# A change to a kernel

A Trainium2 kernel in Tile for eight cores. Each change is traced through the code before it is run; then its result is given, and at the end why.

## The inputs

From the reference program:

~~~python
D_MODEL = 1024
BATCH = 1
SEQ = 512
DEPTH = 1
GRID_W = 64
N_META = 16
NA_HEADS = 8
NA_HEAD_DIM = 64
NA_WIN_ROWS = 8
NA_WIN_COLS = 16
DIFF_HEADS = 4
DIFF_HEAD_DIM = 64
NA_WIDTH = NA_HEADS * NA_HEAD_DIM
DIFF_WIDTH = DIFF_HEADS * 2 * DIFF_HEAD_DIM
N_BRANCH = 2
IN_SPLITS = (NA_WIDTH, NA_WIDTH, NA_WIDTH, DIFF_WIDTH, DIFF_WIDTH, DIFF_WIDTH, D_MODEL, D_MODEL)
IN_COLS = sum(IN_SPLITS)
D_FF = -(-(8 * D_MODEL) // (3 * 256)) * 256
Q_BLOCK = 128
ROPE_THETA = 10000.0
NORM_EPS = 1e-6
SUBLN_EPS = 1e-5
kernel_name = "hybrid_natten_diffattn_gated_block"
_drawn_inputs = setup_float32
def setup_float32(seed: int = 0) -> dict:
    key = jax.random.key(0)
    ks = jax.random.split(key, 20)
    f32 = jnp.float32
    def nrm(k, shape, scale):
        return jax.random.normal(k, shape, f32) * scale
    return {
        "x": nrm(ks[0], (BATCH, SEQ, D_MODEL), 1.0),
        "meta_tokens": nrm(ks[1], (N_META, D_MODEL), 1.0),
        "mix_norm": 1.0 + nrm(ks[2], (DEPTH, D_MODEL), 0.02),
        "w_in": nrm(ks[3], (DEPTH, D_MODEL, IN_COLS), D_MODEL ** -0.5),
        "na_rpb": nrm(ks[4], (DEPTH, NA_HEADS, 2 * NA_WIN_ROWS - 1, 2 * NA_WIN_COLS - 1), 0.1),
        "lambda_q1": nrm(ks[5], (DEPTH, DIFF_HEAD_DIM), 0.1),
        "lambda_k1": nrm(ks[6], (DEPTH, DIFF_HEAD_DIM), 0.1),
        "lambda_q2": nrm(ks[7], (DEPTH, DIFF_HEAD_DIM), 0.1),
        "lambda_k2": nrm(ks[8], (DEPTH, DIFF_HEAD_DIM), 0.1),
        "diff_subln": 1.0 + nrm(ks[9], (DEPTH, 2 * DIFF_HEAD_DIM), 0.02),
        "w_na_out": nrm(ks[10], (DEPTH, NA_WIDTH, D_MODEL), NA_WIDTH ** -0.5),
        "w_diff_out": nrm(ks[11], (DEPTH, DIFF_WIDTH, D_MODEL), DIFF_WIDTH ** -0.5),
        "w_o": nrm(ks[12], (DEPTH, D_MODEL, D_MODEL), D_MODEL ** -0.5),
        "ffn_norm": 1.0 + nrm(ks[13], (DEPTH, D_MODEL), 0.02),
        "w_gate": nrm(ks[14], (DEPTH, D_MODEL, D_FF), D_MODEL ** -0.5),
        "w_up": nrm(ks[15], (DEPTH, D_MODEL, D_FF), D_MODEL ** -0.5),
        "w_down": nrm(ks[16], (DEPTH, D_FF, D_MODEL), D_FF ** -0.5),
        "final_norm": 1.0 + nrm(ks[17], (D_MODEL,), 0.02),
    }
def setup_float32(seed=0):
    import zlib
    import numpy as np
    out = dict(_drawn_inputs(seed))
    spreads = {}
    factors = {'mix_norm': 3.299,
     'na_rpb': 8.0,
     'lambda_q1': 8.0,
     'lambda_k2': 3.286,
     'diff_subln': 5.661,
     'ffn_norm': 3.968,
     'final_norm': 2.868}
    for name, (base, spread) in spreads.items():
        noise = np.random.default_rng([zlib.crc32(name.encode()), seed]).standard_normal(out[name].shape)
        drawn = base * np.exp(spread * noise) if base else spread * noise
        out[name] = __import__('jax').numpy.asarray(drawn.astype(out[name].dtype))
    for name, factor in factors.items():
        out[name] = (out[name] * factor).astype(out[name].dtype)
    return out
def setup_inputs():
    return {k: jnp.asarray(v).astype(jnp.bfloat16) for k, v in setup_float32(0).items()}
~~~

## The kernel

This version passes the check below.

~~~python
import numpy as np
import ml_dtypes
import concourse.bass as bass
from concourse import mybir
BF = mybir.dt.bfloat16
FH = mybir.dt.float16
F32 = mybir.dt.float32
OP = mybir.AluOpType
AF = mybir.ActivationFunctionType
AX = mybir.AxisListType
COMPUTE = {mybir.EngineType.PE, mybir.EngineType.Activation, mybir.EngineType.DVE, mybir.EngineType.Pool, mybir.EngineType.SP}
GROUPS = [list(range(8))]
ALL = ("core_a", "core_b", "hbm")
PARTS = [(0, 16), (16, 32), (48, 16)]
BAND = [0, 1, 3, 4]
ORDER = """
pk0:P pmk:P pmn:P c16m:D pk1:P kNm:D pe0:P bias0:G bias2:D c16:D pcol:P bias1:D pe1:P rc:A uvk:D pdk:P kN:D qN:D pq:P kD:A sn1:P c16q:D uvq:D sn2:P
mn1:D pdq:P mn2:D en1:A v0:P qD:D en2:A nn1:D sd01:P cv0:A nn2:D sd11:P md01:D sn0:P tn2:P md11:D ed01:A v2:P mn0:D ed11:A cn2:D sd10:P cv2:D v3:P
en0:A md10:D nn0:D sd00:P ed10:A sn3:P cv3:D md00:D vm:P v1:P nd1:D cvm:A ed00:A mn3:D vo:P cv1:A nd0:D en3:A td1:P cvo:A nn3:D td0:P cd1:A tn3:P
cd0:A pgs:P tn0:P cn3:D tn1:P gall:A cn0:D po:P cn1:D pon:P osq:A od:A pss:P g1a:P maN0:D rs:D maN1:A pow:G g0a:P dg2:D prb:P g0b:P maD:D ra:G g1b:P
gt0:D th0:A napD:D napG:G tpx:P gt1:D pdf:P rg0:G xT:A th1:A pn0:P rg1:G pn1:P m20:D m10:D mm0:D pxa:P m21:D m11:D mm1:D pxb:P
"""
KIND = [0, 1, 1, 2]
def input_shard_spec():
    return {
        "na_rpb": (None, ALL, None, None),
        "w_gate": (None, None, ALL),
        "w_up": (None, None, ALL),
        "w_down": (None, ALL, None),
    }
def _consts():
    half = 32
    inv = 10000.0 ** (-np.arange(half, dtype=np.float64) / half)
    grid = 16 + np.arange(512).reshape(8, 8, 8).transpose(1, 0, 2).reshape(512)
    pos = np.concatenate([grid, np.arange(16)])
    ang = pos[None, :] * inv[:, None]
    c = np.concatenate([np.cos(ang)] * 4, 0)
    s = np.concatenate([np.sin(ang), -np.sin(ang)] * 2, 0)
    kk = np.stack([c, s], 1)
    g = 0.125 * kk[:, :, 0:512].reshape(128, 2, 64, 2, 4)
    ropeq = np.stack([g[:, :, :, e].reshape(128, 512) for e in range(2)], 0).reshape(256, 512)
    eye = np.eye(128)
    perm = np.zeros((128, 128))
    perm[np.arange(128), np.arange(128) ^ 32] = 1.0
    tabh = np.concatenate([eye, perm], 1).astype(np.float16)
    ropek = kk.reshape(128, 1056).astype(np.float16)
    p = 127 - np.arange(128)
    qq = 8 * (p // 64) + p % 8
    m = np.zeros((128, 2, 3, 32))
    for y, (j, b) in enumerate([(0, 0), (1, 8), (3, 32)]):
        qc = 16 * j + qq
        cs = np.clip(qc - 8, 0, 48)
        kc = b + np.arange(32)
        ok = (kc[None, :] >= cs[:, None]) & (kc[None, :] < cs[:, None] + 16)
        m[:, 0, y] = ok
        m[:, 1, y] = np.where(ok, 0.0, -1e30)
    tabb = np.concatenate([eye, eye[::-1], m.reshape(128, 192), np.tile(np.eye(32), (4, 4)), np.tile(np.eye(16), (8, 4))], 1).astype(ml_dtypes.bfloat16)
    return tabh, ropek, ropeq.astype(np.float16), tabb
def kernel(tc, ins, outs):
    nc = tc.nc
    pid = nc.sync.partition_id()
    par = pid % 2
    tabh_np, ropek_np, ropeq_np, tabb_np = _consts()
    tabh_d = nc.inline_tensor(tabh_np, name="tabh")
    ropek_d = nc.inline_tensor(ropek_np, name="ropek")
    ropeq_d = nc.inline_tensor(ropeq_np, name="ropeq")
    tabb_d = nc.inline_tensor(tabb_np, name="tabb")
    x = ins["x"][0]
    w_in = ins["w_in"][0].rearrange("(k p) c -> p k c", p=128)
    def kp(ap):
        return ap.rearrange("(k p) c -> p k c", p=128)
    with tc.sbuf_pool(name="main", bufs=1) as P, tc.tile_pool(name="scr", bufs=1, space=bass.MemoryType.DRAM) as D:
        hg = [P.tile([128, 4, 8, 64], FH, name=f"hg{h}") for h in range(2)]
        rb = P.tile([128, 8, 64], FH, name="rb")
        rg = [P.tile([128, 8, 64], FH, name=f"rg{i}") for i in range(2)]
        ra = P.tile([128, 8, 64], FH, name="ra")
        xh = [P.tile([128, 8, 8, T], FH, name=f"xh{p}") for p, (o, T) in enumerate(PARTS)]
        r2 = P.tile([128, 8, 64], FH, name="r2")
        yr = [P.tile([128, 8, 8, T], BF, name=f"yr{p}") for p, (o, T) in enumerate(PARTS)]
        oa = [P.tile([4 * T, 8, 256], BF, name=f"oa{p}") for p, (o, T) in enumerate(PARTS)]
        tabb = P.tile([128, 640], BF, name="tabb_s")
        xl = P.tile([64, 1024], BF, name="xl")
        xl2 = P.tile([64, 1024], BF, name="xl2")
        xm = P.tile([16, 1024], BF, name="xm")
        gv = P.tile([17, 128], BF, name="gv")
        z = P.tile([16, 64], BF, name="z")
        zd = D.tile([16, 64], BF, name="zd")
        tabh = P.tile([128, 256], FH, name="tabh_s")
        ropek = P.tile([128, 2, 528], FH, name="ropek_s")
        ropeq = P.tile([128, 2, 256], FH, name="ropeq_s")
        wn = P.tile([128, 8, 128], BF, name="wn")
        wk = P.tile([128, 8, 128], BF, name="wk")
        wq = P.tile([128, 8, 128], BF, name="wq")
        wv = P.tile([128, 8, 192], BF, name="wv")
        wga = P.tile([128, 8, 256], BF, name="wga")
        bz = P.tile([128, 8, 64], BF, name="bz")
        lamv = P.tile([128, 4, 64], BF, name="lamv")
        wna = P.tile([128, 4, 1024], BF, name="wna")
        wdf = P.tile([128, 4, 1024], BF, name="wdf")
        wo = P.tile([128, 8, 1024], BF, name="wo")
        wg = P.tile([128, 8, 352], BF, name="wg")
        wu = P.tile([128, 8, 352], BF, name="wu")
        wd = P.tile([128, 3, 1024], BF, name="wd")
        hd = (pid // 2) * 128
        xr = x.rearrange("(r c) d -> r c d", r=8)
        nc.gpsimd.memset(z[:], 0.0)
        dum = P.tile([128, 1], F32, name="dum")
        nc.vector.memset(dum[:], 0.0)
        nc.scalar.activation(dum[:], dum[:], AF.Exp)
        nc.sync.dma_start(out=xl[:], in_=xr[:, bass.ds(pid * 8, 8), :])
        nc.scalar.dma_start(out=tabb[:], in_=tabb_d[:, :])
        nc.scalar.dma_start(out=gv[0:8], in_=ins["mix_norm"][0].rearrange("(k p) -> k p", p=128))
        nc.scalar.dma_start(out=xm[:], in_=ins["meta_tokens"][:, :])
        nc.scalar.dma_start(out=tabh[:], in_=tabh_d[:, :])
        nc.gpsimd.dma_start(out=z[0:15, 16:47], in_=ins["na_rpb"][0, 0])
        for i, n in enumerate(["lambda_q1", "lambda_q2", "lambda_k1", "lambda_k2"]):
            nc.gpsimd.dma_start(out=lamv[:, i, :], in_=ins[n][0:1, :].to_broadcast([128, 64]))
        nc.sync.dma_start(out=wn[:, :, 0:64], in_=w_in[:, :, bass.ds(pid * 64, 64)])
        nc.sync.dma_start(out=wn[:, :, 64:128], in_=w_in[:, :, bass.ds(pid * 64 + 512, 64)])
        nc.sync.dma_start(out=zd[:], in_=z[:])
        nc.sync.dma_start(out=wk[:], in_=w_in[:, :, bass.ds(hd + 2048, 128)])
        zap = zd[:]
        for a in range(2):
            src = bass.AP(tensor=zap.tensor, offset=zap.offset + 8 * a, ap=[[64, 8], [1, 8], [1, 512]])
            nc.sync.dma_start(out=bz[64 * a:64 * a + 64].rearrange("p a b -> p (a b)"), in_=src)
        grow = {T: P.tile([4 * T, 256], BF, name=f"grow{T}") for T in (16, 32)}
        def late_loads():
            nc.sync.dma_start(out=ropek[:].rearrange("p a t -> p (a t)"), in_=ropek_d[:, :])
            nc.sync.dma_start(out=wq[:], in_=w_in[:, :, bass.ds(hd + 1536, 128)])
            nc.sync.dma_start(out=ropeq[:].rearrange("p a t -> p (a t)"), in_=ropeq_d[bass.ds(par * 128, 128), :])
            nc.sync.dma_start(out=wv[:, :, 64:192], in_=w_in[:, :, bass.ds(hd + 2560, 128)])
            nc.sync.dma_start(out=wv[:, :, 0:64], in_=w_in[:, :, bass.ds(pid * 64 + 1024, 64)])
            nc.sync.dma_start(out=gv[16:17], in_=ins["diff_subln"][0:1, :])
            nc.sync.dma_start(out=gv[8:16], in_=ins["ffn_norm"][0].rearrange("(k p) -> k p", p=128))
            nc.sync.dma_start(out=wga[:], in_=w_in[:, :, bass.ds(pid * 256 + 3072, 256)])
            nc.sync.dma_start(out=xl2[:], in_=x[bass.ds(pid * 64, 64), :])
            nc.sync.dma_start(out=wdf[:], in_=kp(ins["w_diff_out"][0]))
            nc.sync.dma_start(out=wna[:], in_=kp(ins["w_na_out"][0]))
            nc.sync.dma_start(out=wo[:, 0:8:2], in_=kp(ins["w_o"][0])[:, 0:8:2])
            nc.sync.dma_start(out=wo[:, 1:8:2], in_=kp(ins["w_o"][0])[:, 1:8:2])
        def loads_after_gate1():
            nc.sync.dma_start(out=wg[:], in_=kp(ins["w_gate"][0]))
            nc.sync.dma_start(out=wu[:], in_=kp(ins["w_up"][0]))
        def loads_after_merge():
            nc.sync.dma_start(out=wd[:, 0:2], in_=kp(ins["w_down"][0][0:256]))
            nc.sync.dma_start(out=wd[0:96, 2], in_=ins["w_down"][0][256:352])
            for T in (16, 32):
                for q in range(4):
                    nc.sync.dma_start(out=grow[T][T * q:T * q + T], in_=ins["final_norm"][256 * q:256 * q + 256].rearrange("(o d) -> o d", o=1).to_broadcast([T, 256]))
        identb = tabb[:, 0:128]
        flip = tabb[:, 128:256]
        mask = tabb[:, 256:448].rearrange("p (a y c) -> p a y c", a=2, y=3)
        identh = tabh[:, 0:128]
        permh = tabh[:, 128:256]
        mhalf = P.tile([128, 2], F32, name="mhalf")
        nc.vector.memset(mhalf[:], -0.5)
        onesb = P.tile([128, 512], BF, name="onesb")
        nc.vector.memset(onesb[:], 1.0)
        onesh = P.tile([128, 128], FH, name="onesh")
        nc.vector.memset(onesh[:], 1.0)
        pn = [P.tile([128, 384], FH, name=f"pn{t}") for t in range(4)]
        pa = [P.tile([128, 640], FH, name=f"pa{t}") for t in range(2)]
        vtm = P.tile([128, 192], FH, name="vtm")
        nc.gpsimd.memset(vtm[:], 0.0)
        for t in range(4):
            nc.gpsimd.memset(pn[t][:, 272:384], 0.0)
        for t in range(2):
            nc.gpsimd.memset(pa[t][:, 528:640], 0.0)
        vn = P.tile([128, 6, 64], FH, name="vn")
        va = P.tile([128, 4, 192], FH, name="va")
        mg = [P.tile([128, 8, 64], FH, name=f"mg{i}") for i in range(2)]
        ma = P.tile([128, 8, 64], FH, name="ma")
        hl = P.tile([128, 8, 64], FH, name="hl")
        hm = P.tile([128, 8, 16], FH, name="hm")
        qN = P.tile([64, 512], FH, name="qN")
        kN = P.tile([64, 528], FH, name="kN")
        qD = P.tile([128, 256], FH, name="qD")
        kD = P.tile([128, 528], FH, name="kD")
        xT = P.tile([128, 8, 64], BF, name="xT")
        x1 = [P.tile([128, 8, T], BF, name=f"x1{p}") for p, (o, T) in enumerate(PARTS)]
        xg = [P.tile([128, 8, T], FH, name=f"xg{p}") for p, (o, T) in enumerate(PARTS)]
        rall = P.tile([64, 2], F32, name="rall")
        nc.vector.memset(rall[:], 1.0)
        nlam = P.tile([128, 1], F32, name="nlam")
        gall = P.tile([128, 17], F32, name="gall")
        gmix = P.tile([128, 8], FH, name="gmix")
        fold = {T: P.tile([4 * T, 4 * T], F32, name=f"fold{T}") for T in (16, 32)}
        nc.gpsimd.tensor_copy(fold[32][:], tabb[:, 448:576])
        nc.gpsimd.tensor_copy(fold[16][:], tabb[0:64, 576:640])
        shared = [hg[0], hg[1], rb, ra, rg[0], rg[1], r2] + xh + yr + oa
        with tc.collective(replica_groups=GROUPS, sems=16, shared_outs=[t[:] for t in shared]) as cc:
            def flat(ap):
                n = len(ap.shape)
                return ap if n == 3 else ap.rearrange("p s a f -> p s (a f)")
            def gather(i, dst, src, pat="R p f -> S p R f"):
                inc = cc.remote_dma_broadcast_einops(dst, src, remote_sem=cc.sems[i], repeat=pat)
                cc.wait_inc(cc.sems[i], inc, acquire=[dst])
            def a2a(i, dst, src):
                inc = cc.remote_dma_broadcast_einops(flat(dst), flat(src), remote_sem=cc.sems[i], rearrange="R P S F -> S P R F")
                cc.wait_inc(cc.sems[i], inc, acquire=[dst])
            with tc.manual_schedule(engines=COMPUTE), tc.psum_pool(name="ps1", bufs=4) as PS, tc.sbuf_pool(name="w1", bufs=2) as W:
                warm = PS.tile([128, 512], F32, tag="sd", name="warm", bufs=2)
                def dummy(n):
                    for i in range(n):
                        nc.tensor.matmul(warm[:], onesb[:, 0:128], onesb[:], start=True, stop=True)
                ppar = nc.tensor.partition_id() % 2
                vpar = nc.vector.partition_id() % 2
                dummy(4)
                pgm = PS.tile([128, 8], BF, tag="mm", name="pgm")
                nc.tensor.transpose(pgm[:], gv[0:8, :], identb[0:8, 0:8])
                nc.vector.tensor_copy(gmix[:], pgm[:])
                dummy(2)
                tp = PS.tile([128, 8, 64], BF, tag="mm", name="tp")
                for k in range(8):
                    nc.tensor.transpose(tp[:, k, :], xl[:, 128 * k:128 * k + 128], identb[0:64, 0:64])
                dummy(6)
                for h in range(2):
                    sl = slice(4 * h, 4 * h + 4)
                    nc.vector.tensor_tensor(hl[:, sl], tp[:, sl], gmix[:, sl].unsqueeze(2).to_broadcast([128, 4, 64]), OP.mult)
                    gather(h, hg[h][:], hl[:, sl], "R p k f -> S p k R f")
                junk = W.tile([64, 1024], BF, tag="junk", name="junk")
                nc.scalar.activation(junk[:], xl[:], AF.Square, accum_out=rall[:, 0:1])
                junk2 = W.tile([16, 1024], BF, tag="junk", name="junk2")
                nc.scalar.activation(junk2[:], xm[:], AF.Square, accum_out=rall[0:16, 1:2])
                nc.vector.tensor_scalar(rall[:], rall[:], 1.0 / 1024, 1e-6, OP.mult, OP.add)
                nc.gpsimd.tensor_tensor(rall[:], rall[:], mhalf[0:64], OP.pow)
                dgl = W.tile([64, 80], FH, tag="dg", name="dgl")
                nc.vector.tensor_scalar(dgl[:, 0:64], identh[0:64, 0:64], rall[:, 0:1], None, OP.mult)
                nc.vector.tensor_scalar(dgl[:, 64:80], identh[0:64, 0:16], rall[:, 1:2], None, OP.mult)
                prl = PS.tile([128, 80], F32, tag="mm", name="prl")
                nc.tensor.matmul(prl[:], onesh[0:64, :], dgl[:], start=True, stop=True)
                rl = P.tile([128, 80], FH, name="rl")
                nc.vector.tensor_copy(rl[:], prl[:])
                gather(2, rb[:], rl[:, 0:64])
                nc.vector.tensor_copy(ropek[0:1, 0, 0:1], rl[0:1, 0:1])
                late_loads()
                rm = rl[:, 64:80]
                tpm = PS.tile([128, 8, 16], BF, tag="mm", name="tpm")
                for k in range(8):
                    nc.tensor.transpose(tpm[:, k, :], xm[:, 128 * k:128 * k + 128], identb[0:16, 0:16])
                nc.vector.tensor_tensor(hm[:], tpm[:], gmix[:].unsqueeze(2).to_broadcast([128, 8, 16]), OP.mult)
                def hs(k, a=slice(0, 8), c=slice(0, 64)):
                    return hg[k // 4][:, k % 4, a, c]
                def lambdas():
                    lprod = W.tile([128, 2, 64], F32, tag="lp", name="lprod")
                    lsum = W.tile([128, 2], F32, tag="ls", name="lsum")
                    nc.vector.tensor_tensor(lprod[:], lamv[:, 0:2, :], lamv[:, 2:4, :], OP.mult)
                    nc.vector.reduce_sum(lsum[:], lprod[:], axis=AX.X)
                    nc.scalar.activation(lsum[:], lsum[:], AF.Exp)
                    nc.vector.tensor_tensor(nlam[:], lsum[:, 1:2], lsum[:, 0:1], OP.subtract)
                    nc.vector.tensor_scalar(nlam[:], nlam[:], -0.2, None, OP.add)
                lambdas()
                bt = P.tile([128, 3, 4, 8, 8], BF, name="bt")
                def bias(y, eng):
                    o = [16, 8, 0][y]
                    bv = bt[:, y].rearrange("p b r c -> p r b c")
                    mv = [mask[:, i, y].rearrange("p (b c) -> p b c", b=4).unsqueeze(1).to_broadcast([128, 8, 4, 8]) for i in range(2)]
                    eng.tensor_tensor(bv, bz[:, :, o:o + 32].rearrange("p r (b c) -> p r b c", b=4), mv[0], OP.mult)
                    eng.tensor_tensor(bv, bv, mv[1], OP.add)
                rbf = rb[:].rearrange("p r c -> p (r c)")
                rbq = rb[:].rearrange("p b (r c) -> p (b r) c", c=8)
                e0 = identh[:, 0:1]
                st = {}
                ops = {}
                rc = W.tile([128, 8], F32, tag="rc", name="rc")
                c16 = W.tile([128, 528], FH, tag="c16", name="c16")
                uvk = W.tile([128, 2, 528], FH, tag="uvk", name="uvk")
                c16q = W.tile([128, 256], FH, tag="c16q", name="c16q")
                uvq = W.tile([128, 2, 256], FH, tag="uvq", name="uvq")
                ptn = P.tile([128, 4, 3, 128], FH, name="ptn")
                ptd = P.tile([128, 5, 2, 128], FH, name="ptd")
                osq = W.tile([128, 256], BF, tag="osq", name="osq")
                od = W.tile([128, 256], F32, tag="od", name="od")
                rs = W.tile([128, 2], F32, tag="rs", name="rs")
                dg2 = W.tile([128, 2, 128], FH, tag="dg2", name="dg2")
                def op(f):
                    ops[f.__name__] = f
                    return f
                def copy(e, out, in_, scale=None):
                    if scale is None:
                        (nc.scalar.copy if e == "A" else nc.vector.tensor_copy)(out, in_)
                    elif e == "A":
                        nc.scalar.activation(out, in_, AF.Copy, scale=scale)
                    else:
                        nc.vector.tensor_scalar(out, in_, scale, None, OP.mult)
                def psum(shape, dtype, name, tag="mm"):
                    st[name] = PS.tile(shape, dtype, tag=tag, name=name, bufs=2 if tag == "sd" else 4)
                    return st[name]
                def small(name):
                    return W.tile([128, 1], F32, tag=name, name=name, bufs=8)
                def proj(out, w, lo, hi):
                    for k in range(lo, hi):
                        nc.tensor.matmul(out, w[:, k, :], hs(k), start=k == 0, stop=k == 7)
                def meta(out, w):
                    for k in range(8):
                        nc.tensor.matmul(out, w[:, k, :], hm[:, k, :], start=k == 0, stop=k == 7)
                ops["pe0"] = lambda e: proj(psum([128, 512], F32, "pe")[:], wn, 0, 4)
                ops["pe1"] = lambda e: proj(st["pe"][:], wn, 4, 8)
                ops["pmn"] = lambda e: meta(psum([128, 16], F32, "pmn")[:], wn)
                ops["pk0"] = lambda e: proj(psum([128, 512], F32, "pk")[:], wk, 0, 4)
                ops["pk1"] = lambda e: proj(st["pk"][:], wk, 4, 8)
                ops["pmk"] = lambda e: meta(psum([128, 16], F32, "pmk")[:], wk)
                @op
                def pcol(e):
                    t = psum([128, 8], F32, "pcol", "sd")
                    for i in range(7):
                        nc.tensor.matmul(t[:, i:i + 1], rb[:, i:i + 2, :].rearrange("p a b -> p (a b)"), e0, start=True, stop=True)
                    nc.tensor.matmul(t[0:16, 7:8], rm, e0, start=True, stop=True)
                @op
                def rc_(e):
                    copy(e, rc[:, 0:7], st["pcol"][:, 0:7])
                    copy(e, rc[0:16, 7:8], st["pcol"][0:16, 7:8])
                ops["rc"] = rc_
                ops["qN"] = lambda e: nc.vector.scalar_tensor_tensor(qN[:], st["pe"][0:64], 0.125, rbf[0:64], OP.mult, OP.mult)
                ops["kN"] = lambda e: nc.vector.tensor_tensor(kN[:, 0:512], st["pe"][64:128], rbf[64:128], OP.mult)
                ops["kNm"] = lambda e: nc.vector.tensor_tensor(kN[:, 512:528], st["pmn"][64:128], rm[64:128], OP.mult)
                for y in range(3):
                    ops[f"bias{y}"] = lambda e, y=y: bias(y, nc.vector if e == "D" else nc.gpsimd)
                ops["c16"] = lambda e: nc.vector.tensor_tensor(c16[:, 0:512], st["pk"][:], rbf, OP.mult)
                ops["c16m"] = lambda e: nc.vector.tensor_tensor(c16[:, 512:528], st["pmk"][:], rm, OP.mult)
                ops["uvk"] = lambda e: nc.vector.tensor_tensor(uvk[:], ropek[:], c16[:].unsqueeze(1).to_broadcast([128, 2, 528]), OP.mult)
                @op
                def pdk(e):
                    t = psum([128, 1024], F32, "pdk", "sd")
                    for i, m in enumerate((identh, permh)):
                        nc.tensor.matmul(t[:, 0:512], m, uvk[:, i, 0:512], start=i == 0, stop=i == 1)
                    for i, m in enumerate((identh, permh)):
                        nc.tensor.matmul(t[:, 512:528], m, uvk[:, i, 512:528], start=i == 0, stop=i == 1)
                ops["kD"] = lambda e: copy(e, kD[:], st["pdk"][:, 0:528])
                @op
                def pq(e):
                    t = psum([128, 256], F32, "pq")
                    for k in range(8):
                        nc.tensor.matmul(t[:], wq[:, k, :], hg[k // 4][:, k % 4].rearrange("p b (r c) -> p (b r) c", c=8)[:, :, bass.ds(ppar * 4, 4)], start=k == 0, stop=k == 7)
                ops["c16q"] = lambda e: nc.vector.tensor_tensor(c16q[:].rearrange("p (g c) -> p g c", c=4), st["pq"][:].rearrange("p (g c) -> p g c", c=4), rbq[:, :, bass.ds(vpar * 4, 4)], OP.mult)
                ops["uvq"] = lambda e: nc.vector.tensor_tensor(uvq[:], ropeq[:], c16q[:].unsqueeze(1).to_broadcast([128, 2, 256]), OP.mult)
                @op
                def pdq(e):
                    t = psum([128, 256], F32, "pdq")
                    for i, m in enumerate((identh, permh)):
                        nc.tensor.matmul(t[:], m, uvq[:, i, :], start=i == 0, stop=i == 1)
                ops["qD"] = lambda e: copy(e, qD[:], st["pdq"][:])
                def sn(j):
                    s = psum([128, 272], F32, f"sn{j}")
                    lhs = qN[:, 128 * j:128 * j + 128]
                    nc.tensor.matmul(s[:, 0:256], lhs, kN[:, 64 * BAND[j]:64 * BAND[j] + 256], start=True, stop=False)
                    nc.tensor.matmul(s[:, 0:256], flip, bt[:, KIND[j]].rearrange("p b r c -> p (b r c)"), start=False, stop=True)
                    nc.tensor.matmul(s[:, 256:272], lhs, kN[:, 512:528], start=True, stop=True)
                def rowmax(n, w):
                    nm = st["m" + n] = small("nm")
                    nc.vector.tensor_reduce(nm[:], st["s" + n][:, 0:w], AX.X, OP.max, negate=True)
                def expo(n, w, p):
                    sm = st["z" + n] = small("sm")
                    nc.scalar.activation(p[:, 0:w], st["s" + n][:, 0:w], AF.Exp, bias=st["m" + n][:], accum_out=sm[:])
                def nn(j):
                    sm = st[f"zn{j}"]
                    nc.vector.reciprocal(sm[:], sm[:])
                    nc.vector.tensor_scalar(pn[j][:, 0:272], pn[j][:, 0:272], sm[:], None, OP.mult)
                def tn(j):
                    t = psum([128, 3, 128], FH, f"tn{j}")
                    for kb in range(3):
                        nc.tensor.transpose(t[:, kb, :], pn[j][:, 128 * kb:128 * kb + 128], identh)
                for j in range(4):
                    ops[f"sn{j}"] = lambda e, j=j: sn(j)
                    ops[f"mn{j}"] = lambda e, j=j: rowmax(f"n{j}", 272)
                    ops[f"en{j}"] = lambda e, j=j: expo(f"n{j}", 272, pn[j])
                    ops[f"nn{j}"] = lambda e, j=j: nn(j)
                    ops[f"tn{j}"] = lambda e, j=j: tn(j)
                    ops[f"cn{j}"] = lambda e, j=j: copy(e, ptn[:, j], st[f"tn{j}"][:])
                def sd(t, c):
                    lo = 64 * c
                    s = psum([128, 1024], F32, f"sd{t}{c}", "sd")
                    qs = qD[lo:lo + 64, 128 * t:128 * t + 128]
                    nc.tensor.matmul(s[:, 0:512], qs, kD[lo:lo + 64, 0:512], start=True, stop=True)
                    nc.tensor.matmul(s[:, 512:528], qs, kD[lo:lo + 64, 512:528], start=True, stop=True)
                def ed(t, c):
                    p = st["p", t, c] = W.tile([128, 528], FH, tag=f"pc{c}", name="pc")
                    expo(f"d{t}{c}", 528, p)
                def nd(t):
                    s0, s1 = st[f"zd{t}0"], st[f"zd{t}1"]
                    p0, p1 = st["p", t, 0], st["p", t, 1]
                    nc.vector.reciprocal(s0[:], s0[:])
                    nc.vector.reciprocal(s1[:], s1[:])
                    nc.vector.tensor_scalar(p0[:], p0[:], s0[:], None, OP.mult)
                    nc.vector.tensor_tensor(s1[:], s1[:], nlam[:], OP.mult)
                    nc.vector.scalar_tensor_tensor(pa[t][:, 0:528], p1[:], s1[:], p0[:], OP.mult, OP.add)
                def td(t):
                    tpp = psum([128, 5, 128], FH, f"td{t}", "sd")
                    for kb in range(5):
                        nc.tensor.transpose(tpp[:, kb, :], pa[t][:, 128 * kb:128 * kb + 128], identh)
                for t in range(2):
                    for c in range(2):
                        ops[f"sd{t}{c}"] = lambda e, t=t, c=c: sd(t, c)
                        ops[f"md{t}{c}"] = lambda e, t=t, c=c: rowmax(f"d{t}{c}", 528)
                        ops[f"ed{t}{c}"] = lambda e, t=t, c=c: ed(t, c)
                    ops[f"nd{t}"] = lambda e, t=t: nd(t)
                    ops[f"td{t}"] = lambda e, t=t: td(t)
                    ops[f"cd{t}"] = lambda e, t=t: copy(e, ptd[:, :, t, :], st[f"td{t}"][:])
                def ht(k, i):
                    return hs(k, slice(i, i + 2)).rearrange("p a b -> p (a b)")
                def v(i):
                    t = psum([128, 192], F32, f"v{i}")
                    for k in range(8):
                        nc.tensor.matmul(t[:], ht(k, 2 * i), wv[:, k, :], start=k == 0, stop=k == 7)
                for i in range(4):
                    ops[f"v{i}"] = lambda e, i=i: v(i)
                    ops[f"cv{i}"] = lambda e, i=i: copy(e, va[:, i, :], st[f"v{i}"][:], rc[:, 2 * i:2 * i + 1])
                @op
                def vm(e):
                    t = psum([16, 192], F32, "vm")
                    for k in range(8):
                        nc.tensor.matmul(t[:], hm[:, k, :], wv[:, k, :], start=k == 0, stop=k == 7)
                ops["cvm"] = lambda e: copy(e, vtm[0:16, :], st["vm"][:], rc[0:16, 7:8])
                @op
                def vo(e):
                    t = psum([128, 3, 64], F32, "vo")
                    for i in range(3):
                        for k in range(8):
                            nc.tensor.matmul(t[:, i, :], ht(k, 2 * i + 1), wv[:, k, 0:64], start=k == 0, stop=k == 7)
                @op
                def cvo(e):
                    for i in range(3):
                        copy(e, vn[:, 2 * i + 1, :], st["vo"][:, i, :], rc[:, 2 * i + 1:2 * i + 2])
                ops["pgs"] = lambda e: nc.tensor.transpose(psum([128, 17], BF, "pgs")[:], gv[:], identb[0:17, 0:17])
                ops["gall"] = lambda e: copy(e, gall[:], st["pgs"][:])
                @op
                def po(e):
                    t = psum([128, 256], F32, "po")
                    for kb in range(5):
                        nc.tensor.matmul(t[:], va[:, kb, 64:192] if kb < 4 else vtm[:, 64:192], ptd[:, kb].rearrange("p t q -> p (t q)"), start=kb == 0, stop=kb == 4)
                ops["osq"] = lambda e: nc.scalar.activation(osq[:], st["po"][:], AF.Square)
                ops["od"] = lambda e: copy(e, od[:], st["po"][:], gall[:, 16:17])
                @op
                def pss(e):
                    t = psum([128, 2], F32, "pss")
                    for i in range(2):
                        nc.tensor.matmul(t[:, i:i + 1], osq[:, 128 * i:128 * i + 128], onesb[:, 0:1], start=True, stop=True)
                ops["rs"] = lambda e: nc.vector.tensor_scalar(rs[:], st["pss"][:], 1.0 / 128, 1e-5, OP.mult, OP.add)
                ops["pow"] = lambda e: nc.gpsimd.tensor_tensor(rs[:], rs[:], mhalf[:], OP.pow)
                ops["dg2"] = lambda e: [nc.vector.tensor_scalar(dg2[:, i, :], identh, rs[:, i:i + 1], 0.8, OP.mult, OP.mult) for i in range(2)]
                ops["prb"] = lambda e: nc.tensor.matmul(psum([128, 256], F32, "prb")[:], onesh[:], dg2[:].rearrange("p a b -> p (a b)"), start=True, stop=True)
                ops["maD"] = lambda e: nc.vector.tensor_tensor(ma[:, :, 0:32].rearrange("p s (b c) -> p b s c", c=4), od[:].rearrange("p (b s c) -> p b s c", b=8, c=4),
                                                               st["prb"][:].rearrange("p (b s c) -> p b s c", b=8, c=4), OP.mult)
                @op
                def pon(e):
                    t = psum([64, 8, 64], F32, "pon")
                    for j in range(4):
                        for kb in range(3):
                            i = BAND[j] + 2 * kb
                            lhs = vtm[:, 0:64] if kb == 2 else va[:, i // 2, 0:64] if i % 2 == 0 else vn[:, i, :]
                            nc.tensor.matmul(t[:, 2 * j:2 * j + 2].rearrange("p s c -> p (s c)"), lhs, ptn[:, j, kb, :], start=kb == 0, stop=kb == 2)
                for u in range(2):
                    ops[f"maN{u}"] = lambda e, u=u: copy(e, ma[64 * u:64 * u + 64, :, 32:64].rearrange("p s (b c) -> p b s c", c=4),
                                                         st["pon"][:].rearrange("p b (s c) -> p b s c", c=8)[:, :, :, 4 * u:4 * u + 4])
                ops["ra"] = lambda e: a2a(3, ra[:], ma[:])
                for i in range(2):
                    ops[f"g{i}a"] = lambda e, i=i: proj(psum([128, 512], F32, f"g{i}")[:], wga[:, :, 128 * i:128 * i + 128], 0, 4)
                    ops[f"g{i}b"] = lambda e, i=i: proj(st[f"g{i}"][:], wga[:, :, 128 * i:128 * i + 128], 4, 8)
                def gt(i):
                    t = st["gt", i] = W.tile([128, 512], F32, tag="gt", name="gt")
                    nc.vector.tensor_tensor(t[:], st[f"g{i}"][:], rbf, OP.mult)
                def th(i):
                    for u in range(2):
                        nc.scalar.activation(mg[i][:, :, 32 * u:32 * u + 32].rearrange("p s (b c) -> p b s c", c=4),
                                             st["gt", i][:].rearrange("p (b s c) -> p b s c", b=8, c=8)[:, :, :, 4 * u:4 * u + 4], AF.Tanh, scale=0.5)
                def rg_(i):
                    a2a(4 + i, rg[i][:], mg[i][:])
                    if i == 1:
                        nc.gpsimd.tensor_copy(wg[0:1, 0, 0:1], mg[1][0:1, 7, 63:64])
                        loads_after_gate1()
                for i in range(2):
                    ops[f"gt{i}"] = lambda e, i=i: gt(i)
                    ops[f"th{i}"] = lambda e, i=i: th(i)
                    ops[f"rg{i}"] = lambda e, i=i: rg_(i)
                @op
                def tpx(e):
                    t = psum([128, 8, 64], BF, "tpx")
                    for k in range(8):
                        nc.tensor.transpose(t[:, k, :], xl2[:, 128 * k:128 * k + 128], identb[0:64, 0:64])
                ops["xT"] = lambda e: copy(e, xT[:], st["tpx"][:])
                nap = P.tile([128, 4, 64], FH, name="nap")
                m2, m1, mm = [[W.tile([128, 4, 64], d, tag=f"{n}{g}", name=f"{n}{g}") for g in range(2)] for n, d in (("mb", F32), ("mc", F32), ("mm", BF))]
                def nap_(u, eng):
                    for e in range(2):
                        eng(nap[64 * e:64 * e + 64, :, 32 * u:32 * u + 32], ra[64 * u:64 * u + 64, e::2, 32:64])
                ops["napD"] = lambda e: nap_(0, nc.vector.tensor_copy)
                ops["napG"] = lambda e: nap_(1, nc.gpsimd.tensor_copy)
                @op
                def pdf(e):
                    t = psum([128, 8, 64], F32, "pdf")
                    for d in range(8):
                        for k in range(4):
                            nc.tensor.matmul(t[:, d, :], wdf[:, k, 128 * d:128 * d + 128], ra[:, 2 * k:2 * k + 2, 0:32], start=k == 0, stop=k == 3)
                def pna(g):
                    t = psum([128, 4, 64], F32, f"pn{g}")
                    for d in range(4):
                        for k in range(4):
                            c = 256 * d + 128 * g
                            nc.tensor.matmul(t[:, d, :], wna[:, k, c:c + 128], nap[:, k, :], start=k == 0, stop=k == 3)
                for g in range(2):
                    ops[f"pn{g}"] = lambda e, g=g: pna(g)
                    ops[f"m2{g}"] = lambda e, g=g: nc.vector.scalar_tensor_tensor(m2[g][:], rg[g][:, 4:8], 1.0, st["pdf"][:, g::2], OP.add, OP.mult)
                    ops[f"m1{g}"] = lambda e, g=g: nc.vector.scalar_tensor_tensor(m1[g][:], rg[g][:, 0:4], 1.0, st[f"pn{g}"][:], OP.add, OP.mult)
                    ops[f"mm{g}"] = lambda e, g=g: nc.vector.tensor_tensor(mm[g][:], m1[g][:], m2[g][:], OP.add)
                def px(kg):
                    t = psum([128, 8, 64], F32, "px") if kg == 0 else st["px"]
                    for d in range(8):
                        for k in range(4):
                            nc.tensor.matmul(t[:, d, :], wo[:, 2 * k + kg, 128 * d:128 * d + 128], mm[kg][:, k, :].rearrange("p (h b c) -> p b h c", h=2, c=4),
                                             start=kg == 0 and k == 0 and d == 0, stop=kg == 1 and k == 3 and d == 7, skip_group_check=True)
                ops["pxa"] = lambda e: px(0)
                ops["pxb"] = lambda e: px(1)
                for step in ORDER.split():
                    name, e = step.split(":")
                    ops[name](e)
                px = st["px"]
                dummy(8)
                xsq = W.tile([128, 8, 64], BF, tag="xsq", name="xsq")
                for p, (o, T) in enumerate(PARTS):
                    sl = slice(o, o + T)
                    nc.vector.scalar_tensor_tensor(x1[p][:], px[:, :, sl], 0.5, xT[:, :, sl], OP.mult, OP.add)
                    nc.vector.tensor_tensor(xg[p][:], x1[p][:], gall[:, 8:16].unsqueeze(2).to_broadcast([128, 8, T]), OP.mult)
                    nc.scalar.activation(xsq[:, :, sl], x1[p][:], AF.Square)
                    if p == 0:
                        gather(6, xh[0][:], xg[0][:], "R p k f -> S p R k f")
                        nc.gpsimd.tensor_copy(wd[0:1, 0, 0:1], xg[0][0:1, 0, 0:1])
                        loads_after_merge()
                pr = PS.tile([64, 1], F32, tag="mm", name="pr")
                for k in range(8):
                    nc.tensor.matmul(pr[:], xsq[:, k, :], onesb[:, 0:1], start=k == 0, stop=k == 7)
                rx = W.tile([64, 1], F32, tag="rx", name="rx")
                nc.vector.tensor_scalar(rx[:], pr[:], 1.0 / 1024, 1e-6, OP.mult, OP.add)
                nc.gpsimd.tensor_tensor(rx[:], rx[:], mhalf[0:64, 0:1], OP.pow)
                dummy(4)
                dg3 = W.tile([64, 64], FH, tag="dg3", name="dg3")
                nc.vector.tensor_scalar(dg3[:], identh[0:64, 0:64], rx[:], None, OP.mult)
                prx = PS.tile([128, 64], F32, tag="mm", name="prx")
                nc.tensor.matmul(prx[:], onesh[0:64, :], dg3[:], start=True, stop=True)
                rxb = W.tile([128, 64], FH, tag="rxb", name="rxb")
                nc.scalar.copy(rxb[:], prx[:])
                gather(9, r2[:], rxb[:])
                gather(7, xh[1][:], xg[1][:], "R p k f -> S p R k f")
                gather(8, xh[2][:], xg[2][:], "R p k f -> S p R k f")
                dummy(7)
            with tc.psum_pool(name="ps3", bufs=3, reuse_waits="tile") as PS, tc.sbuf_pool(name="w3", bufs=2) as W:
                act, un, red = {}, {}, {}
                def mm(p, f):
                    o, T = PARTS[p]
                    m = 128 if f < 2 else 96
                    if f == 0:
                        act[p] = W.tile([128, 3, 8 * T], BF, tag=f"act{p}", name="act", bufs=1)
                    pgu = PS.tile([128, 2, 8, T], F32, tag="pg", name="pgu")
                    for i, w in enumerate((wg, wu)):
                        for k in range(8):
                            nc.tensor.matmul(pgu[:m, i], w[:, k, 128 * f:128 * f + m], xh[p][:, :, k, :], start=k == 0, stop=k == 7)
                    un[p, f] = pgu
                def e1(p, f):
                    o, T = PARTS[p]
                    m = 128 if f < 2 else 96
                    rv = r2[:, :, o:o + T]
                    gs = W.tile([128, 8, T], F32, tag="gs", name="gs")
                    nc.vector.tensor_tensor(gs[:m], un[p, f][:m, 0], rv[:m], OP.mult)
                    th = W.tile([128, 8, T], F32, tag="th", name="th")
                    nc.scalar.activation(th[:m], gs[:m], AF.Tanh, scale=0.5)
                    gr = W.tile([128, 8, T], F32, tag="gr", name="gr")
                    nc.gpsimd.tensor_tensor(gr[:m], gs[:m], rv[:m], OP.mult)
                    un[p, f, 1] = th, gr
                def e2(p, f):
                    o, T = PARTS[p]
                    m = 128 if f < 2 else 96
                    th, gr = un[p, f, 1]
                    sg = W.tile([128, 8, T], F32, tag="sg", name="sg")
                    nc.vector.scalar_tensor_tensor(sg[:m], th[:m], 1.0, gr[:m], OP.add, OP.mult)
                    nc.vector.scalar_tensor_tensor(act[p][:m, f, :].rearrange("p (s t) -> p s t", s=8), sg[:m], 0.5, un[p, f][:m, 1], OP.mult, OP.mult)
                def down(p, hook=None):
                    o, T = PARTS[p]
                    ym = W.tile([128, 8, 8, T], BF, tag=f"ym{p}", name="ym", bufs=1)
                    pys = {}
                    steps = [(0, 0), (0, 1), (1, 0), (1, 1), (2, 0), (2, 1), (0, 2), (1, 2), (2, 2), (3, 0), (3, 1), (3, 2)]
                    for d, f in steps:
                        if hook is not None and (d, f) == (0, 2):
                            hook()
                        if f == 0:
                            pys[d] = PS.tile([128, 2, 8 * T], F32, tag="py", name="py")
                        py = pys[d]
                        m = 128 if f < 2 else 96
                        for e in range(2):
                            nc.tensor.matmul(py[:, e], wd[:m, f, 256 * d + 128 * e:256 * d + 128 * e + 128], act[p][:m, f, :],
                                             start=f == 0 and e == 0, stop=f == 2 and e == 1, skip_group_check=True)
                        if f == 2:
                            (nc.vector.tensor_copy if d % 2 == 0 else nc.scalar.copy)(ym[:, :, 2 * d:2 * d + 2, :].rearrange("p s e f -> p e s f"), py[:].rearrange("p e (s f) -> p e s f", s=8))
                    a2a(10 + p, yr[p][:], ym[:])
                def red_a(p):
                    o, T = PARTS[p]
                    pz = PS.tile([128, 8, T], F32, tag="pg", name="pz")
                    nc.tensor.matmul(pz[:], identb, x1[p][:], start=True, stop=False)
                    for s in range(8):
                        nc.tensor.matmul(pz[:], identb, yr[p][:, s], start=False, stop=s == 7)
                    yb = W.tile([128, 2, 4, T], BF, tag="yb", name="yb")
                    nc.vector.tensor_copy(yb[:], pz[:].rearrange("p (q e) t -> p e q t", e=2))
                    red[p] = yb
                def red_b(p):
                    o, T = PARTS[p]
                    n, yb = 4 * T, red[p]
                    pf = PS.tile([n, 256], F32, tag="pf", name="pf", bufs=1)
                    for e in range(2):
                        nc.tensor.matmul(pf[:, 128 * e:128 * e + 128], yb[:, e].rearrange("p q t -> p (q t)"), identb, start=True, stop=True)
                    junk = W.tile([n, 256], BF, tag="junk", name="junk3")
                    ss = W.tile([n, 1], F32, tag="ss", name="ss")
                    nc.scalar.activation(junk[:], pf[:, 0:256], AF.Square, accum_out=ss[:])
                    pg = W.tile([n, 256], F32, tag="pg", name="pg4")
                    nc.vector.tensor_tensor(pg[:], pf[:, 0:256], grow[T][:], OP.mult)
                    red[p] = pf, ss, pg
                def red_c(p):
                    o, T = PARTS[p]
                    n = 4 * T
                    pf, ss, pg = red[p]
                    pfs = PS.tile([n, 1], F32, tag="pfs", name="pfs", bufs=1)
                    nc.tensor.matmul(pfs[:], fold[T][0:n, 0:n], ss[:], start=True, stop=True)
                    ro = W.tile([n, 1], F32, tag="ro", name="ro")
                    nc.vector.tensor_scalar(ro[:], pfs[:], 1.0 / 1024, 1e-6, OP.mult, OP.add)
                    nc.gpsimd.tensor_tensor(ro[:], ro[:], mhalf[0:n, 0:1], OP.pow)
                    of = W.tile([n, 256], BF, tag="of", name="of")
                    nc.vector.tensor_scalar(of[:], pg[:], ro[:], None, OP.mult)
                    gather(13 + p, oa[p][:], of[:])
                def store(p):
                    o, T = PARTS[p]
                    ov = outs[0][0].rearrange("(r h) (q d) -> q h r d", r=8, q=4)
                    for q in range(4):
                        eng = nc.sync if q % 2 == 0 or p < 1 else nc.scalar
                        eng.dma_start(out=ov[q, o:o + T], in_=oa[p][T * q:T * q + T])
                with tc.manual_schedule(engines=COMPUTE):
                    mm(0, 0)
                    mm(0, 1)
                    e1(0, 0)
                    mm(0, 2)
                    e1(0, 1)
                    e2(0, 0)
                    mm(1, 0)
                    e1(0, 2)
                    e2(0, 1)
                    e2(0, 2)
                    down(0)
                    e1(1, 0)
                    mm(1, 1)
                    e2(1, 0)
                    e1(1, 1)
                    mm(1, 2)
                    e2(1, 1)
                    e1(1, 2)
                    mm(2, 0)
                    e2(1, 2)
                    e1(2, 0)
                    down(1)
                    e2(2, 0)
                    mm(2, 1)
                    e1(2, 1)
                    red_a(0)
                    mm(2, 2)
                    e2(2, 1)
                    e1(2, 2)
                    e2(2, 2)
                    red_b(0)
                    down(2, lambda: (red_c(0), red_a(1)))
                    store(0)
                    red_b(1)
                    red_a(2)
                    red_c(1)
                    red_b(2)
                    red_c(2)
                    store(1)
                    store(2)
~~~

## The check

Each version is built for the chip and then run in the instruction-level simulator with its race detector on. The run must end, and the outputs must be finite and agree with the reference within bounds. A version can fail by a data race, a semaphore race, a deadlock, NaN or inf, wrong values, a read of memory that it has not written, or a refusal by the build. The simulator fills memory that was never written with NaN and refuses most reads of bytes that still belong to an earlier tile. Tile gives a tile its slot at its first write; tiles of one tag take their slots in the order in which the code first writes them, while other ready work may be reordered; a deadlock over slots is found when the kernel is built.

## Change 1, to the kernel above

~~~diff
--- before.py
+++ after.py
@@ -14,11 +14,12 @@
 PARTS = [(0, 16), (16, 32), (48, 16)]
 BAND = [0, 1, 3, 4]
 ORDER = """
-pk0:P pmk:P pmn:P c16m:D pk1:P kNm:D pe0:P bias0:G bias2:D c16:D pcol:P bias1:D pe1:P rc:A uvk:D pdk:P kN:D qN:D pq:P kD:A sn1:P c16q:D uvq:D sn2:P
-mn1:D pdq:P mn2:D en1:A v0:P qD:D en2:A nn1:D sd01:P cv0:A nn2:D sd11:P md01:D sn0:P tn2:P md11:D ed01:A v2:P mn0:D ed11:A cn2:D sd10:P cv2:D v3:P
-en0:A md10:D nn0:D sd00:P ed10:A sn3:P cv3:D md00:D vm:P v1:P nd1:D cvm:A ed00:A mn3:D vo:P cv1:A nd0:D en3:A td1:P cvo:A nn3:D td0:P cd1:A tn3:P
-cd0:A pgs:P tn0:P cn3:D tn1:P gall:A cn0:D po:P cn1:D pon:P osq:A od:A pss:P g1a:P maN0:D rs:D maN1:A pow:G g0a:P dg2:D prb:P g0b:P maD:D ra:G g1b:P
-gt0:D th0:A napD:D napG:G tpx:P gt1:D pdf:P rg0:G xT:A th1:A pn0:P rg1:G pn1:P m20:D m10:D mm0:D pxa:P m21:D m11:D mm1:D pxb:P
+pk0:P0 pmk:P1 pmn:P2 c16m:D pk1:P kNm:D pcol:P0 bias0:D bias2:G pe0:P3 rc:A bias1:D c16:D pe1:P uvk:D pdk:P1 kN:D pq:P1 kD:A qN:D sn3:P2 c16q:D uvq:D
+sn0:P0 mn3:D pdq:P3 mn0:D en3:A v0:P1 qD:D en0:A nn3:D sd01:P0 cv0:A nn0:D sd10:P1 md01:D vm:P2 sn1:P3 cvm:A md10:D ed01:A v3:P0 mn1:D ed10:A sd11:P0
+cv3:D v1:P1 en1:A md11:D nn1:D sd00:P1 ed11:A tn0:P2 cv1:D v2:P0 md00:D cn0:A nd1:D ed00:A sn2:P3 vo:P1 cv2:D mn2:D nd0:D en2:A td1:P0 cvo:A nn2:D
+td0:P1 cd1:A tn3:P2 cd0:A pgs:P0 tn1:P3 cn3:D tn2:P1 gall:A cn1:D po:P2 cn2:D pon:P0 osq:A od:A pss:P3 g0a:P1 maN0:D rs:D maN1:A pow:G g1a:P2 dg2:D
+prb:P3 g0b:P maD:D ra:G g1b:P gt0:D th0:A napD:D napG:G tpx:P0 gt1:D pdf:P3 rg0:G xT:A th1:A pn0:P1 rg1:G pn1:P2 m20:D m10:D mm0:D pxa:P0 m21:D m11:D
+mm1:D pxb:P
 """
 KIND = [0, 1, 1, 2]
 def input_shard_spec():
@@ -199,18 +200,18 @@
                 inc = cc.remote_dma_broadcast_einops(flat(dst), flat(src), remote_sem=cc.sems[i], rearrange="R P S F -> S P R F")
                 cc.wait_inc(cc.sems[i], inc, acquire=[dst])
             with tc.manual_schedule(engines=COMPUTE), tc.psum_pool(name="ps1", bufs=4) as PS, tc.sbuf_pool(name="w1", bufs=2) as W:
-                warm = PS.tile([128, 512], F32, tag="sd", name="warm", bufs=2)
+                warm = PS.tile([128, 512], F32, tag="sd1", name="warm", bufs=1)
                 def dummy(n):
                     for i in range(n):
                         nc.tensor.matmul(warm[:], onesb[:, 0:128], onesb[:], start=True, stop=True)
                 ppar = nc.tensor.partition_id() % 2
                 vpar = nc.vector.partition_id() % 2
                 dummy(4)
-                pgm = PS.tile([128, 8], BF, tag="mm", name="pgm")
+                pgm = PS.tile([128, 8], BF, tag="mm0", name="pgm", bufs=1)
                 nc.tensor.transpose(pgm[:], gv[0:8, :], identb[0:8, 0:8])
                 nc.vector.tensor_copy(gmix[:], pgm[:])
                 dummy(2)
-                tp = PS.tile([128, 8, 64], BF, tag="mm", name="tp")
+                tp = PS.tile([128, 8, 64], BF, tag="mm1", name="tp", bufs=1)
                 for k in range(8):
                     nc.tensor.transpose(tp[:, k, :], xl[:, 128 * k:128 * k + 128], identb[0:64, 0:64])
                 dummy(6)
@@ -227,7 +228,7 @@
                 dgl = W.tile([64, 80], FH, tag="dg", name="dgl")
                 nc.vector.tensor_scalar(dgl[:, 0:64], identh[0:64, 0:64], rall[:, 0:1], None, OP.mult)
                 nc.vector.tensor_scalar(dgl[:, 64:80], identh[0:64, 0:16], rall[:, 1:2], None, OP.mult)
-                prl = PS.tile([128, 80], F32, tag="mm", name="prl")
+                prl = PS.tile([128, 80], F32, tag="mm2", name="prl", bufs=1)
                 nc.tensor.matmul(prl[:], onesh[0:64, :], dgl[:], start=True, stop=True)
                 rl = P.tile([128, 80], FH, name="rl")
                 nc.vector.tensor_copy(rl[:], prl[:])
@@ -235,7 +236,7 @@
                 nc.vector.tensor_copy(ropek[0:1, 0, 0:1], rl[0:1, 0:1])
                 late_loads()
                 rm = rl[:, 64:80]
-                tpm = PS.tile([128, 8, 16], BF, tag="mm", name="tpm")
+                tpm = PS.tile([128, 8, 16], BF, tag="mm3", name="tpm", bufs=1)
                 for k in range(8):
                     nc.tensor.transpose(tpm[:, k, :], xm[:, 128 * k:128 * k + 128], identb[0:16, 0:16])
                 nc.vector.tensor_tensor(hm[:], tpm[:], gmix[:].unsqueeze(2).to_broadcast([128, 8, 16]), OP.mult)
@@ -284,7 +285,7 @@
                     else:
                         nc.vector.tensor_scalar(out, in_, scale, None, OP.mult)
                 def psum(shape, dtype, name, tag="mm"):
-                    st[name] = PS.tile(shape, dtype, tag=tag, name=name, bufs=2 if tag == "sd" else 4)
+                    st[name] = PS.tile(shape, dtype, tag=tag + st.get("slot", "0"), name=name, bufs=1)
                     return st[name]
                 def small(name):
                     return W.tile([128, 1], F32, tag=name, name=name, bufs=8)
@@ -512,7 +513,8 @@
                 ops["pxb"] = lambda e: px(1)
                 for step in ORDER.split():
                     name, e = step.split(":")
-                    ops[name](e)
+                    st["slot"] = e[1:]
+                    ops[name](e[0])
                 px = st["px"]
                 dummy(8)
                 xsq = W.tile([128, 8, 64], BF, tag="xsq", name="xsq")
@@ -525,7 +527,7 @@
                         gather(6, xh[0][:], xg[0][:], "R p k f -> S p R k f")
                         nc.gpsimd.tensor_copy(wd[0:1, 0, 0:1], xg[0][0:1, 0, 0:1])
                         loads_after_merge()
-                pr = PS.tile([64, 1], F32, tag="mm", name="pr")
+                pr = PS.tile([64, 1], F32, tag="mm0", name="pr", bufs=1)
                 for k in range(8):
                     nc.tensor.matmul(pr[:], xsq[:, k, :], onesb[:, 0:1], start=k == 0, stop=k == 7)
                 rx = W.tile([64, 1], F32, tag="rx", name="rx")
@@ -534,7 +536,7 @@
                 dummy(4)
                 dg3 = W.tile([64, 64], FH, tag="dg3", name="dg3")
                 nc.vector.tensor_scalar(dg3[:], identh[0:64, 0:64], rx[:], None, OP.mult)
-                prx = PS.tile([128, 64], F32, tag="mm", name="prx")
+                prx = PS.tile([128, 64], F32, tag="mm1", name="prx", bufs=1)
                 nc.tensor.matmul(prx[:], onesh[0:64, :], dg3[:], start=True, stop=True)
                 rxb = W.tile([128, 64], FH, tag="rxb", name="rxb")
                 nc.scalar.copy(rxb[:], prx[:])
~~~

### Trace

1. The hunks, in the diff's order.
 - `ORDER` is rewritten. PE steps that open a PSUM tile now carry a digit, the neighbourhood heads run 3, 0, 1, 2, `sd10` comes before `sd11`, g0 comes before g1, and the engines of some copies and bias steps change.
 - `warm` moves from tag `sd` with two slots to tag `sd1` with `bufs=1`.
 - `pgm`, `tp`, `prl` and `tpm` move from `mm` (four slots) to `mm0` to `mm3`, one slot each.
 - `psum()` builds its tag as `tag + st.get("slot", "0")` with `bufs=1`.
 - The step loop stores `e[1:]` in `st["slot"]` and passes `e[0]`.
 - `pr` moves to `mm0` and `prx` to `mm1`.

2. Does the new tag string ever name something unintended? For `pk0:P0` the loop sets slot "0" and engine "P", and `psum` yields `mm0`. For `pk1:P` the slot is "" but `pk1` only does `proj(st["pk"][:], wk, 4, 8)` and opens no tile. The same holds for `pe1`, `g0b`, `g1b` and `pxb`, since `px(1)` takes `st["px"]`. Every step that calls `psum` has a digit: pk0, pmk, pmn, pcol, pe0, pdk, pq, the sn, v, sd, tn and td steps, pdq, vm, vo, pgs, po, pon, pss, g0a, g1a, prb, tpx, pdf, pn0, pn1, pxa. The key "slot" collides with no tile name. Naming closes.

3. Does PSUM still fit? `mm0` to `mm3` hold at most 2 KiB per partition each, so four banks. `sd0` and `sd1` are sized by [128, 1024] F32, which is 4 KiB or two banks each, so four banks. The total is 8 banks, the full 16 KiB per partition, as before (4×1 + 2×2). `warm` is one bank inside a two-bank slot. Space closes.

4. Are the data dependences of the new order met?
 - `kN`, `kNm` and `qN` all precede `sn3` in dataflow terms: `qN:D` is written before `sn3:P2` in the text, and `bias2:G` (KIND[3] = 2) precedes it too.
 - `sn0` needs kind 0, from `bias0:D`; `sn1` and `sn2` need `bias1:D`. All are earlier.
 - `pdk` follows `uvk`, and `kD` follows `pdk`. `sd01` follows `qD` and `kD`.
 - `cv0`, `cv3` and `cvm` follow `rc:A`.
 - `nd1` follows `ed10` and `ed11`; `nd0` follows `ed00` and `ed01`; `td1` follows `nd1`.
 - `po` reads `ptd` after `cd1` and `cd0`, and `va` after cv0 to cv3. `pon` follows cn0 to cn3 and `cvo`.
 
 No tile is read before its writer.

5. Do the single `mm` slots close a cycle? The succession per slot is as follows.
 - mm0: pgm, pk, sn0, v3, v2, pgs, pon, tpx, px, pr.
 - mm1: tp, pmk, pq, v0, v1, vo, tn2, g0, pn0, prx.
 - mm2: prl, pmn, sn3, vm, tn0, tn3, po, g1, pn1.
 - mm3: tpm, pe, pdq, sn1, sn2, tn1, pss, prb, pdf.
 
 Checking each handover:
 - `sn0` waits for pk's reader `c16:D`, which needs only pk1 on PE, and pk1 is earlier.
 - `pdq` waits for `kN` and `qN`, both before it.
 - `v0` waits for `c16q:D`.
 - `vm` waits for `mn3` and `en3`; `v3` waits for `en0`.
 - `sn1` waits for `qD`.
 - `pgs` waits for `cv2:D`, and `tn2` waits for `cvo:A`.
 - `pn0` waits for `gt0`, `pn1` for `gt1`, `pdf` for `maD`, and `px` for `xT`.
 - `pr` waits for the last `x1` read.
 
 Each awaited reader stands earlier in the text than the writer that waits, so no cycle arises in these four tags.

6. Now the `sd` slots. sd0 takes pcol, sd01, sd11, td1. sd1 takes `warm` first, then pdk, sd10, sd00, td0. For sd0, sd01 waits for `rc:A`. `sd11:P0` waits for `ed01:A`, listed just before `ed10:A sd11:P0`. `td1` waits for `ed11`. That chain closes.

7. The open question is how long `warm` holds sd1. Its first write is in the first `dummy(4)`, so it takes the only slot there. `dummy` runs `nc.tensor.matmul(warm[:], ...)`, and it is called again after the step loop: `px = st["px"]` then `dummy(8)`, then `dummy(4)` before `dg3`, and `dummy(7)` at the end of the block. These all name the same tile object; nothing makes a second `warm`. A tile is released only when all its accessors have finished, so `warm` owns sd1 until the last matmul of `dummy(7)`.

8. Was that harmless before? Yes: with `tag="sd", bufs=2`, `warm` held one slot and the other served pcol, pdk, the four sd tiles and the two td tiles in turn. Tried by hand on the old order: `sd11:P` waits for `ed01:A`, which needs `md01:D` and sd01 only; `sd00:P` waits for `ed10:A`, needing only `md10` and earlier work; `td0:P` waits for `cd1:A`, which needs td1. None waits on a PE step later than itself, so one remaining slot was enough.

9. With the change there is no second slot. The first other tile of sd1 is pdk: `pdk:P1` runs `psum([128, 1024], F32, "pdk", "sd")`, tag `sd1`, `bufs=1`. Its first matmul needs the slot, hence the release of `warm`, hence `dummy(7)`. `dummy(7)` is later on the same PE queue, whose order is held by `tc.manual_schedule(engines=COMPUTE)`, COMPUTE containing PE. So pdk waits on an instruction that stands behind it. Even free of queue order, program order puts `dummy(8)` after `pxb`, which descends from pdk through kD, sd and po. The cycle does not depend on timing, core or data.

10. Could the rewrite of `warm` after the other sd1 tiles instead be a silent overlap? That would need the slot to be handed on while accessors remain, which the release rule excludes. A read of `warm` never occurs, so no stale-read refusal is met first either.

11. The remaining places, briefly. `bias(y, nc.vector if e == "D" else nc.gpsimd)` receives "D" or "G", and its operands are SBUF only. `cv1:D` and `cv2:D` use `tensor_scalar` with a [128,1] scale from PSUM into SBUF, legal on VectorE. `cn0:A` and `cd0:A` copy PSUM to SBUF on ScalarE, also legal. The Trainium skill's PSUM page says GpSimd cannot touch PSUM, and no "G" step reads it: pow, napG, ra, rg and bias2 are all SBUF. Swapping g0 and g1 keeps the `th` and `rg` indices.

12. Weighing: one fault, and it is certain. `pdk` can never obtain sd1, because `warm` keeps it until matmuls issued after everything that depends on pdk. The forecast is a deadlock over slots, found when the kernel is built.

Verdict before the run: it deadlocks (chance of passing: 9 in 100).

### Result

The version deadlocked.

~~~text
concourse.bass_interp.DeadlockException: Deadlock detected!
Tile pdk_377 (needed by I-378, InstMatmult from kernel.py::327) is waiting for a slot of tag 'sd1' of pool 'ps1' (bufs=1); all of that tag's slots are held by warm_220.
If the tiles on a line above must be live at the same time, raise bufs= for their tag or give some of them another tag.
Core 0, ins I-379, InstMatmult from kernel.py::327 deadlocked waiting for instruction I-378, InstMatmult from kernel.py::327 to start in instruction I-379
Core 0, ins I-380, InstMatmult from kernel.py::329 deadlocked waiting for instruction I-379, InstMatmult from kernel.py::327 to start in instruction I-380
Core 0, ins I-381, InstMatmult from kernel.py::329 deadlocked waiting for instruction I-380, InstMatmult from kernel.py::329 to start in instruction I-381
Core 0, ins I-381, InstMatmult from kernel.py::329 deadlocked waiting for instruction I-379, InstMatmult from kernel.py::327 to start in instruction I-381
Core 0, ins I-384, InstMatmult from kernel.py::335 deadlocked waiting for instruction I-381, InstMatmult from kernel.py::329 to start in instruction I-384
Core 0, ins I-385, InstMatmult from kernel.py::335 deadlocked waiting for instruction I-384, InstMatmult from kernel.py::335 to start in instruction I-385
Core 0, ins I-386, InstMatmult from kernel.py::335 deadlocked waiting for instruction I-385, InstMatmult from kernel.py::335 to start in instruction I-386
Core 0, ins I-389, InstMatmult from kernel.py::335 deadlocked waiting for instruction I-388, InstMatmult from kernels/tile_own_0
~~~

## Trying a fix

Step 9, resting on step 7, already found this fault: pdk_377 is the tile of `pdk:P1`, I-378 its first matmul, and warm_220 the holder of the one `sd1` slot. The repair must end `warm` before `pdk` and give the later `dummy` calls another tile.

~~~diff
--- before.py
+++ after.py
@@ -517,4 +517,5 @@
                     ops[name](e[0])
                 px = st["px"]
+                warm = PS.tile([128, 512], F32, tag="sd1", name="warm2", bufs=1)
                 dummy(8)
                 xsq = W.tile([128, 8, 64], BF, tag="xsq", name="xsq")
~~~

`dummy` looks `warm` up at each call, so the first tile ends with `dummy(6)` and `pdk` gets `sd1`. `warm2` then waits for `cd0:A`, which stands earlier. PSUM stays at 8 banks. Recounting the other handovers of `mm0` to `mm3`, `sd0` and `sd1` finds each awaited reader earlier in the text. What remains is a fault of another kind in the new order that the deadlock hid, which looks unlikely. Chance of passing: 91 in 100.

The patched version passed the check.

The run confirms the repair and bears out the forecast's recount of the handovers, for the simulator only; the patched version was not run on a chip. The patch cures the fault. It keeps the whole of change 1. The one wait it adds, for `cd0:A`, is already met, since `po` reads `ptd` earlier on PE than `dummy(8)`. The printed lines show no other tile used on both sides of the step loop in this way.

## Why change 1 failed

The rule, from the settled facts and the message: a tile takes its slot at its first write and keeps it until its last accessor is done. A tile that is written again behind another tile of its only slot, on a queue of fixed order, makes that queue wait on itself.

The same `dummy` lines, all writing one `warm` tile, stand in the passing kernel. There tag `sd` had `bufs=2`, so `warm` could hold one slot throughout.

On a chip. The build stops while the instructions are being ordered, so no program exists and nothing reaches a chip.

The trace in hindsight. Steps 7 and 9 decided it: one `warm` tile across the loop, and pdk as the next tile of its only slot. Step 8 names the protection correctly.

Step 9 has an aside that does not hold as an argument for a cycle without queue order: "Even free of queue order, program order puts `dummy(8)` after `pxb`". `dummy` reads only `onesb` and writes `warm`, so no data ties it to `pxb`; PE's fixed order alone puts it there. Step 12 says that the last matmuls on `warm` are issued "after everything that depends on pdk". That is too wide: the feed-forward matmuls of the second block depend on pdk too and stand after `dummy(7)`. The cycle needs only that `dummy(8)` stands behind pdk on PE.

Step 6 says `ed01:A` is "listed just before `ed10:A sd11:P0`"; `v3:P0 mn1:D` stand between, and the handover it argues for still holds. Step 1 says "the neighbourhood heads run 3, 0, 1, 2", but these indices are query blocks: `qN` is a [64, 512] tile of one head per core, and `sn(j)` takes its columns `128 * j:128 * j + 128`.

The slot successions of steps 5 and 6 agree with `ORDER` on recount.

To carry over. When a change splits a shared PSUM tag into one-slot tags, list for each slot every tile in write order and find each tile's last accessor, including uses through a helper called after the loop. A tile used on both sides of another tile of its slot, on a queue of fixed order, blocks itself.
